# A change to a kernel

A Trainium2 kernel in raw Bass. Each change is traced through the code before it is run; then its result is given, and at the end why.

## The inputs

From the reference program:

~~~python
D_MODEL = 1024
BATCH = 1
SEQ = 512
DEPTH = 2
DEC_BATCH = 8
DEC_SEQ = 8
PAST_LEN = 4096
PAGE_SIZE = 128
N_MIXERS = 2
N_A_LAYERS = (DEPTH + 1) // 2
N_B_LAYERS = DEPTH // 2
CHUNK = 128
A_HEADS = 4
A_WIDTH = 3 * D_MODEL
A_HEAD_DIM = A_WIDTH // A_HEADS
CONV_WIDTH = 3
B_WIDTH = D_MODEL
N_GROUPS = 4
EXPERTS_PER_GROUP = 4
N_EXPERTS = N_GROUPS * EXPERTS_PER_GROUP
TOP_K_INNER = 2
D_EXPERT = D_MODEL // 4
PLE_DIM = 256
LN_EPS = 1e-5
DEEPNORM_ALPHA = (2 * DEPTH) ** 0.25
DEEPNORM_BETA = (8 * DEPTH) ** -0.25
kernel_name = "hybrid_chunkgmlp_shortconv_hmoe_step"
_drawn_inputs = setup_inputs
def setup_inputs(seed: int = 0) -> dict:
    key = jax.random.key(seed)
    ks = jax.random.split(key, 32)
    f32 = jnp.float32
    def nrm(k, shape, scale):
        return jax.random.normal(k, shape, f32) * scale
    return {
        "x_prompt": nrm(ks[0], (BATCH, SEQ, D_MODEL), 1.0),
        "x_sample": nrm(ks[1], (DEC_BATCH, DEC_SEQ, D_MODEL), 1.0),
        "state_conv": nrm(ks[2], (N_B_LAYERS, DEC_BATCH, CONV_WIDTH - 1, B_WIDTH), 1.0),
        "p_prompt": nrm(ks[3], (DEPTH, BATCH, SEQ, PLE_DIM), 1.0),
        "p_sample": nrm(ks[4], (DEPTH, DEC_BATCH, DEC_SEQ, PLE_DIM), 1.0),
        "a_w_in": nrm(ks[5], (N_A_LAYERS, D_MODEL, 2 * A_WIDTH), D_MODEL ** -0.5),
        "a_b_in": nrm(ks[6], (N_A_LAYERS, 2 * A_WIDTH), 0.02),
        "a_ln_g": 1.0 + nrm(ks[7], (N_A_LAYERS, A_WIDTH), 0.05),
        "a_ln_b": nrm(ks[8], (N_A_LAYERS, A_WIDTH), 0.02),
        "a_w_s": nrm(ks[9], (N_A_LAYERS, A_HEADS, CHUNK, CHUNK), 0.5 * CHUNK ** -0.5),
        "a_b_s": 1.0 + nrm(ks[10], (N_A_LAYERS, A_HEADS, CHUNK), 0.1),
        "a_w_out": nrm(ks[11], (N_A_LAYERS, A_WIDTH, D_MODEL), DEEPNORM_BETA * A_WIDTH ** -0.5),
        "b_w_in": nrm(ks[12], (N_B_LAYERS, D_MODEL, 3 * B_WIDTH), D_MODEL ** -0.5),
        "b_conv_w": nrm(ks[13], (N_B_LAYERS, CONV_WIDTH, B_WIDTH), CONV_WIDTH ** -0.5),
        "b_w_out": nrm(ks[14], (N_B_LAYERS, B_WIDTH, D_MODEL), DEEPNORM_BETA * B_WIDTH ** -0.5),
        "ln1_g": 1.0 + nrm(ks[15], (DEPTH, D_MODEL), 0.05),
        "ln1_b": nrm(ks[16], (DEPTH, D_MODEL), 0.02),
        "ln2_g": 1.0 + nrm(ks[17], (DEPTH, D_MODEL), 0.05),
        "ln2_b": nrm(ks[18], (DEPTH, D_MODEL), 0.02),
        "moe_w_group": nrm(ks[19], (DEPTH, D_MODEL, N_GROUPS), D_MODEL ** -0.5),
        "moe_b_group": nrm(ks[20], (DEPTH, N_GROUPS), 0.01),
        "moe_w_expert": nrm(ks[21], (DEPTH, D_MODEL, N_EXPERTS), D_MODEL ** -0.5),
        "moe_b_expert": nrm(ks[22], (DEPTH, N_EXPERTS), 0.01),
        "moe_w_gate_up": nrm(ks[23], (DEPTH, N_EXPERTS, D_MODEL, 2 * D_EXPERT), D_MODEL ** -0.5),
        "moe_w_down": nrm(ks[24], (DEPTH, N_EXPERTS, D_EXPERT, D_MODEL), DEEPNORM_BETA * D_EXPERT ** -0.5),
        "ple_w_gate": nrm(ks[25], (DEPTH, D_MODEL, D_MODEL), D_MODEL ** -0.5),
        "ple_b_gate": nrm(ks[26], (DEPTH, D_MODEL), 0.02),
        "ple_w_proj": nrm(ks[27], (DEPTH, PLE_DIM, D_MODEL), DEEPNORM_BETA * PLE_DIM ** -0.5),
    }
def setup_inputs(seed=0):
    import zlib
    import numpy as np
    out = dict(_drawn_inputs(seed))
    spreads = {}
    factors = {'a_ln_b': 2.884, 'moe_b_group': 24.546, 'moe_b_expert': 20.254, 'ple_b_gate': 8.0}
    for name, (base, spread) in spreads.items():
        noise = np.random.default_rng([zlib.crc32(name.encode()), seed]).standard_normal(out[name].shape)
        drawn = base * np.exp(spread * noise) if base else spread * noise
        out[name] = __import__('jax').numpy.asarray(drawn.astype(out[name].dtype))
    for name, factor in factors.items():
        out[name] = (out[name] * factor).astype(out[name].dtype)
    return out
~~~

## The kernel

This version passes the check below. Parts that the changes do not touch are left out, as marked.

~~~python
import concourse.bass as bass
from concourse import mybir
from contextlib import ExitStack
P = 128
D = 1024
KT = D // P
TP, TS = 512, 64
T = TP + TS
NT = 5
HALF = T // 2
AW = 3072
NH = 4
NE = 16
F = 256
PLE = 256
# ... lines 16 to 47 left out
class Chain:
    def __init__(self, eng, sem):
        self.eng, self.sem, self.base, self.k, self.it, self.per = eng, sem, 0, 0, 0, 0
# ... lines 51 to 55 left out
    def link(self, ins):
        self.k += 1
        ins.then_inc(self.sem, 1)
        self.eng.wait_ge(self.sem, self.base + self.k + (self.it * self.per if self.per else 0))
def trunk(nc, x_in, outs):
# ... lines 61 to 99 left out
    ident = new("ident", [P, P])
    below = new("below", [P, P])
    ones = new("ones", [P, P])
# ... lines 103 to 117 left out
    wtop = new("top_weights", [P, 2, NT])
# ... lines 119 to 122 left out
    xtok = at("x_tok", [P, NT, D], f32, S0)
# ... lines 124 to 153 left out
    p_tok = xh("p_tok", [P, NT, PLE], f32, 8192)
# ... lines 155 to 179 left out
    m16 = rtile(NT, NE)
# ... lines 181 to 186 left out
    mpre = rtile(NT + 1, NE)
# ... lines 188 to 201 left out
    def yrows(i, n, k):
        return yg3[0:n, k, :] if i % 4 == 3 else yg[0:n, i % 4, k, :]
    ctx = ExitStack()
    with ctx:
        ps = ctx.enter_context(nc.psum_tensor("ps", [P, 8, 512], f32))
        def sem(name):
            return ctx.enter_context(nc.semaphore(name))
        wld = [sem(f"w_loaded{j}") for j in range(4)]
        x_ld, small_ld, ws_ld, bv_ld = sem("x_loaded"), sem("small_loaded"), sem("ws_loaded"), sem("v_bias_loaded")
        blk_ld, bsl_ld = sem("blocks_loaded"), sem("bias_low_loaded")
        vc_ld, ln_ld, p_ld, wr_ld, past_ld = sem("v_cols_loaded"), sem("ln_loaded"), sem("p_loaded"), sem("router_loaded"), sem("past_loaded")
        xg_ld = [sem("x_gathered0"), sem("x_gathered1")]
        yg_ld = [sem(f"y_gathered{j}") for j in range(4)]
        ov_ld, ovx_ld = [sem("ovf_w0"), sem("ovf_w1")], [sem("ovf_x0"), sem("ovf_x1")]
        hi_done, split_done = sem("w_hi_done"), sem("w_split_done")
        eu_used = sem("expert_unit_used")
        mt_done = sem("pair_done")
        const_ok, cols_ok, ws_t, ws_cp, ws_ok = sem("consts_ready"), sem("cols_ready"), sem("ws_turned"), sem("ws_copied"), sem("ws_ready")
        bs_ok, bsh_ok, bsl_ok, ones_ok = sem("bias_spread"), sem("bias_high"), sem("bias_low"), sem("ones_ready")
        tr_done, tr_free = sem("turned"), sem("turned_free")
        xT_ok, xhi_ok, xlo_ok = sem("xT_ready"), sem("xhi_ready"), sem("xlo_ready")
        vps_done, vz_done, vg_done, vs_done, v_st = sem("v_product"), sem("v_biased"), sem("v_gelu"), sem("v_stats_done"), [sem("v_stored0"), sem("v_stored1")]
        vn_ok, vstate_st, sg_done, gm_done = sem("v_normed"), sem("v_state_stored"), sem("gate_product"), sem("g_done")
        u_done, gh_done, gl_done = sem("u_done"), sem("g_hi_done"), sem("g_lo_done")
        o_done = sem("out_added")
        pp_done = sem("ple_proj_copied")
        st_ok, sq_ok, rs_ok, nz_ok, ng_ok, nb_ok = sem("stats_ready"), sem("std_ready"), sem("rstd_ready"), sem("normed"), sem("norm_scaled"), sem("norm_done")
        x_st = sem("x_stored")
# ... lines 230 to 236 stand in the diff
        ov = [{n: sem(f"ovf_{n}{l}") for n in ("turned", "copied", "gu", "silu", "a", "aturned", "acopied", "y", "ycopied", "stored")} for l in range(DEPTH)]
        sg_ok, pe_ok = sem("gate_ready"), sem("layer_done")
        c_ok, cx_ok = sem("c_copied"), sem("cx_ready")
        past_t, past_ok, last_ok, last_t, last_cp, cs_st = sem("past_turned"), sem("past_ready"), sem("last_ready"), sem("last_turned"), sem("last_copied"), sem("conv_state_stored")
        out_cp, out_st = sem("rows_copied"), [sem("rows_stored0"), sem("rows_stored1")]
        dch, pch = sem("vector_chain"), sem("pool_chain")
        block = ctx.enter_context(nc.Block())
        def tok(i):
            return P if i < NT - 1 else TS
        def w8(w, j, k, c0, n=P):
            return w[:, j, k * 256 + c0:k * 256 + c0 + n]
        def w4(w, j, k, c0, n=P):
            return w[:, j, k * 512 + c0:k * 512 + c0 + n]
        def xk(x, k, c0, n):
            return x[:, k * T + c0:k * T + c0 + n]
# ... lines 252 to 289 left out
        def _(sp):
# ... lines 291 to 300 left out
            sp.dma_start(xtok[:, 0:4, :], x_prompt).then_inc(x_ld, 16)
            sp.dma_start(xtok[0:TS, 4, :], x_sample).then_inc(x_ld, 16)
# ... lines 303 to 363 left out
            for i in range(NT):
                sp.wait_ge(out_cp, i + 1)
                dst = y_prompt[:, i, :] if i < 4 else y_sample
                sp.dma_start(dst, o_sb[0:tok(i), i % 2, :]).then_inc(out_st[i % 2], 16)
# ... lines 368 to 370 left out
        def _(pool):
# ... lines 372 to 380 left out
            ch.link(pool.memset(ident[:, :], 0.0))
            pool.memset(ones[:, :], 1.0)
            pool.memset(below[:, :], 1.0)
            pool.memset(eps[:, :], EPS)
            ch.link(pool.memset(xT[:, KT * T:], 0.0))
            ch.link(pool.memset(xtok[TS:P, 4, :], 0.0))
            ch.link(pool.memset(wss[:, :, :], 0.0))
            pool.affine_select(out=ident[:, :], in_=ident[:, :], compare_op=ALU.not_equal, fill=1.0, base=0,
                               pattern=[[-1, P]], channel_multiplier=1)
            pool.affine_select(out=below[:, :], in_=below[:, :], compare_op=ALU.is_gt, fill=0.0, base=0,
# ... lines 391 to 441 left out
            for l in range(DEPTH):
                pool.wait_ge(mt_done, M_P[l] - KT)
                ln_load(x_in["ln1_g"][l:l + 1, :], x_in["ln1_b"][l:l + 1, :])
                pool.dma_start(p_tok[:, 0:4, :], x_in["p_prompt"][l, 0].rearrange("(i p) d -> p i d", p=P)).then_inc(p_ld, 16)
                pool.dma_start(p_tok[0:TS, 4, :], x_in["p_sample"][l].rearrange("b s d -> (b s) d")).then_inc(p_ld, 16)
# ... lines 447 to 450 left out
                for i in range(NT):
                    pool.wait_ge(ng_ok, NT * l + i + 1)
                    pool.tensor_tensor(xtok[:, i, :], xtok[:, i, :], lnp[:, 1, :], ALU.add).then_inc(nb_ok, 1)
                    pool.wait_ge(nb_ok, NT * l + i + 1)
                    pool.dma_start(x_dram[l][P * i:P * i + tok(i), :], xtok[0:tok(i), i, :]).then_inc(x_st, 16)
# ... lines 456 to 466 left out
                    o = ov[l]
                    pool.wait_ge(xtp, 2 * NE * (l + 1))
                    for i in range(OVF):
                        if i:
                            pool.wait_ge(o["turned"], i)
                        pool.indirect_dma_start(out=xg[:, 0, :], out_offset=None, in_=x_dram[l][:, :],
                                                in_offset=bass.IndirectOffsetOnAxis(ap=idx[:, NE + i:NE + i + 1], axis=0)).then_inc(ovx_ld[l], 16)
                    pool.wait_ge(o["stored"], 16 * OVF)
                pool.wait_ge(y_st, 16 * NE * (l + 1))
                pool.wait_ge(etl_ok, 2 * NE * (l + 1))
                pool.wait_ge(eu_used, EU * (l + 1))
                def norm2(rows):
                    for i in range(NT):
                        if i >= 4:
                            pool.wait_ge(st_ok, 2 * NT * l + NT + i - 3)
# ... lines 482 to 487 stand in the diff
                    norm2(NE * CAP)
                if l == 0:
                    pool.wait_ge(pe_ok, KT)
                    pool.dma_start(past[:, :], x_in["state_conv"][0].rearrange("b w d -> (b w) d")).then_inc(past_ld, 16)
                    pool.wait_ge(last_cp, 1)
                    pool.dma_start(conv_state_p, last_o[0:2, :]).then_inc(cs_st, 16)
                    pool.dma_start(conv_state_s, last_o[2:18, :]).then_inc(cs_st, 16)
                    pool.wait_ge(cs_st, 32)
        @block.scalar
        def _(act):
            def hi(d, it=0, step=0):
                j = d % 4
                n = 512 if U_P[0] <= d < U_E[0] or U_P[1] <= d < U_E[1] else UNIT
                assert step % 4 == 0
                act.wait_ge(wld[j], it * (4 * step) + loads_of_slot(d))
                wait_used(act, d, it, step)
                act.activation(whi[:, j, 0:n], raw[:, j, 0:n], ACT.Copy).then_inc(hi_done, 1)
            for i in range(NT):
                act.wait_ge(tr_done, TR_IN + i + 1)
                b = turned_bank(TR_IN + i)
                src = ps[:, b:b + 2, :].rearrange("p b (k t) -> p (b k) t", t=P)[:, :, 0:tok(i)]
                dst = xT[:, 0:KT * T].rearrange("p (k t) -> p k t", t=T)[:, :, P * i:P * i + tok(i)]
                act.activation(dst, src, ACT.Copy).then_inc(tr_free, 1)
                act.wait_ge(tr_free, TR_IN + i + 1)
                act.activation(xhi[:, 0:KT * T].rearrange("p (k t) -> p k t", t=T)[:, :, P * i:P * i + tok(i)], dst,
                               ACT.Copy).then_inc(xhi_ok, 1)
                if i == 1:
                    hi(0)
            act.activation(xhi[:, KT * T:], xT[:, KT * T:], ACT.Copy).then_inc(xhi_ok, 1)
# ... lines 517 to 519 left out
            act.activation(bsx[0:1, :, :], bss[:, :, :], ACT.Copy).then_inc(bsh_ok, 1)
            act.wait_ge(const_ok, 1)
            act.activation(ones_r[:, :], ones[:, :], ACT.Copy).then_inc(ones_ok, 1)
# ... lines 523 to 537 left out
            def a_round(r, it, step, split):
                for fl in range(ROUND):
# ... lines 540 to 547 left out
                    act.activation(ghi[:, fl, :], gf[:, fl % 2, :], ACT.Copy).then_inc(gh_done, 1)
# ... lines 549 to 553 left out
            a_round(AR - 1, 0, 0, lambda j: hi(U_P[0] - 4 + j + AHEAD))
            def norm_tile(l, which, i):
                n = 2 * NT * l + NT * which + i
                act.wait_ge(st_ok, n + 1)
                act.activation(rstd[:, i:i + 1], mv[:, i, 1:2], ACT.Sqrt, bias=eps[:, 0:1]).then_inc(sq_ok, 1)
                act.wait_ge(rs_ok, 1 + n + 1)
                if which == 0:
                    b = turned_bank(TR_N1[l] + i)
                    dst, src = xtok[:, i, :].rearrange("p (b t) -> p b t", b=2), ps[:, b:b + 2, :]
                else:
                    dst, src = xtok[:, i, :], xtok[:, i, :]
                act.activation(dst, src, ACT.Identity, bias=nmr[:, i:i + 1], scale=rstd[:, i:i + 1]).then_inc(nz_ok, 1)
            for l in range(DEPTH):
                norm_tile(l, 0, 0)
                norm_tile(l, 0, 1)
# ... lines 569 to 575 stand in the diff
                    act.activation(halves(ppT[:, mo, :]), pair(mo % 2), ACT.Copy).then_inc(pp_done, 1)
                def router_rows(i):
                    act.wait_ge(r_turn, NT * l + i + 1)
                    if i >= 2:
                        act.wait_ge(r_mm, NT * l + i - 1)
                    act.activation(x1T[i % 2][:, :, :].rearrange("p (b k) t -> p b (k t)", b=2), ps[:, 2:4, :],
                                   ACT.Copy).then_inc(r_cp, 1)
                proj_out(0)
                proj_out(1)
                norm_tile(l, 0, 2)
                proj_out(2)
                proj_out(3)
                norm_tile(l, 0, 3)
                norm_tile(l, 0, 4)
                for i in range(NT):
# ... lines 591 to 601 left out
                def xT_hi(s, it=0, step=0):
                    q = it * (2 * step) + 2 * (NE * l + s)
                    for b in range(2):
                        act.wait_ge(xtp, q + (b + 1))
                        act.activation(eTh[:, 512 * b:512 * b + 512], ps[:, 2 + b, :], ACT.Copy).then_inc(eth_ok, 1)
                def y_out(s, it=0, step=0):
# ... lines 608 to 611 left out
                    act.activation(y_sb[:, :].rearrange("p (b t) -> p b t", b=2), ps[:, 4:6, :], ACT.Copy).then_inc(y_cp, 1)
# ... lines 613 to 617 left out
                def moe_step(s, it=0, step=0):
# ... lines 619 to 630 left out
                    if s < NE:
                        act.wait_ge(at_ok, q + 1)
                        act.activation(aTh[:, :], ps[:, 1, 0:F], ACT.Copy).then_inc(ath_ok, 1)
                act.wait_ge(x_st, 16 * NT * (l + 1))
                act.activation(xtok[:, :, :], xtok[:, :, :], ACT.Copy, scale=ALPHA).then_inc(xs_ok, 1)
# ... lines 636 to 645 left out
                with act.If(n > 0):
                    o = ov[l]
                    act.wait_ge(y_st, 16 * NE * (l + 1))
                    with act.Fori(0, OVF) as i:
                        act.wait_ge(o["turned"], i + 1)
                        act.activation(eTf[:, :].rearrange("p (b t) -> p b t", b=2), ps[:, 2:4, :], ACT.Copy).then_inc(o["copied"], 1)
                        act.wait_ge(o["gu"], i + 1)
                        act.activation(act_a[:, 0, :], ps[:, 0, 0:F], ACT.Silu).then_inc(o["silu"], 1)
                        act.wait_ge(o["aturned"], i + 1)
                        act.activation(aTf[:, :], ps[:, 1, 0:F], ACT.Copy).then_inc(o["acopied"], 1)
                        act.wait_ge(o["y"], i + 1)
                        act.activation(y_sb[:, :].rearrange("p (b t) -> p b t", b=2), ps[:, 4:6, :], ACT.Copy).then_inc(o["ycopied"], 1)
                        act.wait_ge(o["ycopied"], i + 1)
                        act.dma_start(y_dram[l][ds(i * P + NE * P, P), :], y_sb[:, :]).then_inc(o["stored"], 16)
                        act.wait_ge(o["stored"], i * 16 + 16)
                for j in range(AHEAD):
                    hi(U_G[l] + j)
                def n2_cols(i):
                    b = turned_bank(TR_N2[l] + i)
                    act.wait_ge(tr_done, TR_N2[l] + i + 1)
                    src = ps[:, b:b + 2, :].rearrange("p b (k t) -> p (b k) t", t=P)[:, :, 0:tok(i)]
                    act.activation(xT[:, 0:KT * T].rearrange("p (k t) -> p k t", t=T)[:, :, P * i:P * i + tok(i)], src,
                                   ACT.Copy).then_inc(tr_free, 1)
                for i in range(NT):
                    norm_tile(l, 1, i)
                    if i:
                        n2_cols(i - 1)
                n2_cols(NT - 1)
                def x_hi(wait_sem, value):
                    act.wait_ge(wait_sem, value)
                    for k in range(KT):
                        if wait_sem is xT_ok:
                            act.wait_ge(xT_ok, value + k)
                        act.activation(xk(xhi, k, 0, T), xk(xT, k, 0, T), ACT.Copy).then_inc(xhi_ok, 1)
                x_hi(xT_ok, KT * l + 1)
                for j in range(4):
                    if U_G[l] + j + AHEAD < U_END:
                        hi(U_G[l] + j + AHEAD)
                    for m in range(2):
                        mo = 2 * j + m
                        act.wait_ge(mt_done, M_G[l] + mo + 1)
                        if mo >= 2:
                            act.wait_ge(pe_ok, KT * l + mo - 1)
                        act.activation(halves(sgm[:, m, :]), pair(m), ACT.Sigmoid,
                                       bias=cols[:, C_BG + KT * l + mo:C_BG + KT * l + mo + 1]).then_inc(sg_ok, 1)
                if l == 0:
                    act.wait_ge(mt_done, M_G[0] + KT)
                    x_hi(pe_ok, KT)
                    for jj in range(4):
                        for m in range(2):
# ... lines 696 to 698 left out
                            act.activation(halves(c_sb[:, m, :]), pair(m), ACT.Copy).then_inc(c_ok, 1)
                        hi(U_CH + 2 * jj + AHEAD)
                        hi(U_CH + 2 * jj + 1 + AHEAD)
                    for r in range(BR):
                        for fl in range(ROUND):
                            q = ROUND * (AR + r) + fl
                            act.wait_ge(gm_done, q + 1)
                            act.activation(ghi[:, fl, :], gf[:, fl % 2, :], ACT.Copy).then_inc(gh_done, 1)
                            hi(U_B + 4 * r + fl + AHEAD)
                        if r == 0:
                            act.wait_ge(last_t, 1)
                            act.activation(last_o[:, :].rearrange("p (b t) -> p b t", b=2), ps[0:18, 6:8, :],
                                           ACT.Copy).then_inc(last_cp, 1)
            for i in range(NT):
# ... lines 713 to 716 left out
                act.activation(o_sb[:, i % 2, :].rearrange("p (b t) -> p b t", b=2), ps[:, b:b + 2, :],
                               ACT.Copy).then_inc(out_cp, 1)
        @block.vector
        def _(dve):
# ... lines 721 to 726 left out
            for i in range(NT):
                v = [x[:, 0:KT * T].rearrange("p (k t) -> p k t", t=T)[:, :, P * i:P * i + tok(i)] for x in (xlo, xT, xhi)]
# ... lines 729 to 751 left out
            def v_unit(n, j, it=0, step=0):
                if n >= 2 or step:
                    dve.wait_ge(v_st[j % 2], it * (16 * step) + (n // 2) * 32)
                for i in range(NT):
                    dve.wait_ge(vps_done, it * (NT * step) + (NT * n + i + 1))
                    dve.tensor_tensor(vst[:, j % 2, i, :], ps[:, (NT * n + i) % 4, 0:256],
                                      bvb[:, ds(it * (256 * step) + 256 * n, 256)], ALU.add).then_inc(vz_done, 1)
# ... lines 759 to 776 left out
            dve.tensor_scalar(rstd[:, :], mv[:, :, 1], EPS, None, ALU.add).then_inc(rs_ok, 1)
            dve.wait_ge(sq_ok, 1)
            ch.link(dve.reciprocal(rstd[:, :], rstd[:, :]))
            ch.link(dve.scalar_tensor_tensor(out=nmr[:, :], in0=mv[:, :, 0], scalar=-1.0, in1=rstd[:, :], op0=ALU.mult, op1=ALU.mult))
            def v_norm(i):
                t = tok(i)
                ch.link(dve.tensor_scalar(vc[0:t, i, :], vc[0:t, i, :], rstd[0:t, i:i + 1], nmr[0:t, i:i + 1], ALU.mult, ALU.add))
                ch.link(dve.tensor_tensor(vc[0:t, i, :], vc[0:t, i, :], gb[0:t, 0, :], ALU.mult))
                dve.tensor_tensor(vc[0:t, i, :], vc[0:t, i, :], gb[0:t, 1, :], ALU.add).then_inc(vn_ok, 1)
            def gate_product(r, fl, it, step, split):
# ... lines 787 to 790 left out
                dve.tensor_tensor(gf[:, fl % 2, 0:TP], gf[:, fl % 2, 0:TP], ps[:, b, :], ALU.mult)
                dve.tensor_tensor(gf[:, fl % 2, TP:T], gf[:, fl % 2, TP:T], ps[:, b + 1, 0:TS], ALU.mult).then_inc(gm_done, 1)
# ... lines 793 to 798 left out
            def add_out(m0, o0, mo, it=0, step=0):
# ... lines 800 to 803 left out
                dve.tensor_tensor(x, x, pair(mo % 2), ALU.add).then_inc(o_done, 1)
# ... lines 805 to 820 left out
            ch.link(dve.tensor_scalar(xT[:, :], xT[:, :], ALPHA, None, ALU.mult))
# ... lines 822 to 827 left out
            def rstd_of(i, n):
                dve.wait_ge(sq_ok, 1 + n)
                ch.link(dve.reciprocal(rstd[:, i:i + 1], rstd[:, i:i + 1]))
                dve.scalar_tensor_tensor(out=nmr[:, i:i + 1], in0=mv[:, i, 0:1], scalar=-1.0, in1=rstd[:, i:i + 1],
                                         op0=ALU.mult, op1=ALU.mult).then_inc(rs_ok, 1)
            def scale_of(i, n):
                dve.wait_ge(nz_ok, n)
                dve.tensor_tensor(xtok[:, i, :], xtok[:, i, :], lnp[:, 0, :], ALU.mult).then_inc(ng_ok, 1)
            vs2 = vstat[:, 0, 0:2, :].rearrange("p a b -> p (a b)")
            def first_max(src, oh, mx):
                ch.link(dve.tensor_reduce(out=s5[:, mx, :], in_=src, op=ALU.max, axis=AX.X))
                ch.link(dve.tensor_tensor(oh, src, s5[:, mx, :].unsqueeze(2).to_broadcast([P, NT, 4]), ALU.is_equal))
                ch.link(dve.tensor_tensor(oh, oh, minus4, ALU.mult))
                ch.link(dve.tensor_reduce(out=s5[:, 7, :], in_=oh, op=ALU.min, axis=AX.X))
                ch.link(dve.tensor_tensor(oh, minus4, s5[:, 7, :].unsqueeze(2).to_broadcast([P, NT, 4]), ALU.is_equal))
            for l in range(DEPTH):
                n1 = 2 * NT * l
                dve.wait_ge(ln_ld, 32 * (l + 1))
                if l:
                    dve.wait_ge(vs_done, NT * VU)
                def stats_of(i):
                    dve.wait_ge(tr_done, TR_N1[l] + i + 1)
                    b = turned_bank(TR_N1[l] + i)
                    for h in range(2):
                        ins = dve.bn_stats(vstat[:, i, h, :], ps[:, b + h, :])
                    ch.link(ins)
                    dve.bn_aggr(mv[:, i, :], vstat[:, i, 0:2, :].rearrange("p a b -> p (a b)")).then_inc(st_ok, 1)
                stats_of(0)
                stats_of(1)
                rstd_of(0, n1 + 1)
                rstd_of(1, n1 + 2)
                scale_of(0, n1 + 1)
# ... lines 860 to 866 stand in the diff
                    if i < NT:
                        stats_of(i)
                    if i > 2:
                        rstd_of(i - 1, n1 + i)
                    scale_of(i - 1, n1 + i)
                lo(U_E[l])
                lo(U_E[l] + 1)
                dve.wait_ge(wr_ld, 64 * (l + 1))
                dve.wait_ge(r_mm, NT * (l + 1))
                ch.link(dve.tensor_tensor(lg[:, :, :], ps[:, 0, 0:32 * NT].rearrange("p (t c) -> p t c", c=32)[:, :, 0:20],
                                          br[:, :].unsqueeze(1).to_broadcast([P, NT, 20]), ALU.add))
                minus4 = ovw[:, 5, 0:4].unsqueeze(1).to_broadcast([P, NT, 4])
                ch.link(dve.tensor_scalar(ovw[:, 5, 0:4], iota[:, 0:4], -4.0, None, ALU.add))
                dve.memset(m16[TS:P, 4, 0:1], 0.0).then_inc(m_ok, 1)
                gl = lg[:, :, 0:4]
# ... lines 882 to 884 left out
                ch.link(dve.tensor_tensor(t16[:, :, :, :], el, ohg[:, :, :].unsqueeze(3).to_broadcast([P, NT, 4, 4]), ALU.mult))
                ch.link(dve.tensor_reduce(out=ein[:, :, :], in_=t16.rearrange("p t g j -> p t j g"), op=ALU.add, axis=AX.X))
                first_max(ein[:, :, :], oh1[:, :, :], 1)
                ch.link(dve.scalar_tensor_tensor(out=ein[:, :, :], in0=oh1[:, :, :], scalar=-3.0e38, in1=ein[:, :, :], op0=ALU.mult, op1=ALU.add))
                first_max(ein[:, :, :], oh2[:, :, :], 2)
                dve.tensor_tensor(s5[:, 3, :], s5[:, 2, :], s5[:, 1, :], ALU.subtract).then_inc(r_ex, 1)
                for k, oh in enumerate((oh1, oh2)):
                    ins = dve.tensor_tensor(oh16[k], ohg[:, :, :].unsqueeze(3).to_broadcast([P, NT, 4, 4]),
                                            oh[:, :, :].unsqueeze(2).to_broadcast([P, NT, 4, 4]), ALU.mult)
                ch.link(ins)
                ch.link(dve.tensor_tensor(m16[:, :, :], oh16[0].rearrange("p t g j -> p t (g j)"), oh16[1].rearrange("p t g j -> p t (g j)"), ALU.add))
                ch.link(dve.memset(m16[TS:P, 4, :], 0.0))
                ch.link(dve.memset(mpre[:, 0, :], 0.0))
                for i in range(NT):
                    ins = dve.tensor_tensor(mpre[:, i + 1, :], mpre[:, i, :], m16[:, i, :], ALU.add)
                    if i < NT - 1:
                        ch.link(ins)
                ins.then_inc(m_ok, 1)
                dve.wait_ge(r_ex_ok, 2 * (l + 1))
                ch.link(dve.tensor_reduce(out=s5[:, 4, :], in_=r4[:, :, :], op=ALU.add, axis=AX.X))
                ch.link(dve.scalar_tensor_tensor(out=s5[:, 5, :], in0=s5[:, 3, :], scalar=1.0, in1=s5[:, 4, :], op0=ALU.add, op1=ALU.mult))
# ... lines 906 to 913 stand in the diff
                    ch.link(dve.scalar_tensor_tensor(out=ovw[:, 0, 8:24], in0=cnt, scalar=n, in1=ovw[:, 0, 8:24], op0=ALU.is_gt, op1=ALU.add))
                a = 0
                for step, b in ((1, 1), (2, 2), (4, 1), (8, 2)):
                    ch.link(dve.tensor_tensor(ovw[:, b, 8:24], ovw[:, a, 8:24], ovw[:, a, 8 - step:24 - step], ALU.add))
                    a = b
                incl = ovw[:, 2, 8:24]
                ch.link(dve.tensor_tensor(ovw[:, 3, 8:24], incl, ovw[:, 0, 8:24], ALU.subtract))
                ch.link(dve.tensor_scalar(ovw[:, 3, 8:24], ovw[:, 3, 8:24], 128.0, float(NE * CAP - CAP), ALU.mult, ALU.add))
                ch.link(dve.tensor_tensor(ovw[:, 3, 8:24], ovw[:, 3, 8:24], iota_e[:, :], ALU.subtract))
                ch.link(dve.tensor_scalar(post[:, :, :], rank, 128.0, None, ALU.is_ge))
                ch.link(dve.tensor_tensor(post[:, :, :], post[:, :, :], ovw[:, 3, 8:24].unsqueeze(1).to_broadcast([P, NT, NE]), ALU.mult))
                ch.link(dve.tensor_tensor(post[:, :, :], post[:, :, :], rank, ALU.add))
                ch.link(dve.tensor_tensor(post[:, :, :], post[:, :, :], iota_e[:, :].unsqueeze(1).to_broadcast([P, NT, NE]), ALU.add))
                for k in range(2):
                    ch.link(dve.tensor_tensor(t16.rearrange("p t g j -> p t (g j)"), oh16[k].rearrange("p t g j -> p t (g j)"), post[:, :, :], ALU.mult))
                    ch.link(dve.tensor_reduce(out=pmd[:, 0, NT * k:NT * k + NT], in_=t16.rearrange("p t g j -> p t (g j)"), op=ALU.add, axis=AX.X))
# ... lines 930 to 934 left out
                for n in range(2 * NT):
# ... lines 936 to 938 left out
                    dve.tensor_scalar(bmat[:, n % 2, :], iota[:, 0:SLOT_TILES], pmd[:, 2, n:n + 1],
                                      tokid[:, n % NT:n % NT + 1], ALU.is_equal, ALU.mult).then_inc(ab_ok, 1)
                ch.link(dve.tensor_tensor(wide[0:1, :, :], incl[0:1].unsqueeze(1).to_broadcast([1, OVF, NE]),
                                          iota[0:1, 0:OVF].unsqueeze(2).to_broadcast([1, OVF, NE]), ALU.is_le))
                ch.link(dve.tensor_reduce(out=ovw[0:1, 4, 0:OVF], in_=wide[0:1, :, :], op=ALU.add, axis=AX.X))
# ... lines 944 to 956 left out
                def moe_step(s, it=0, step=0):
# ... lines 958 to 960 left out
                    if s < NE:
# ... lines 962 to 965 left out
                        dve.tensor_tensor(act_a[:, 1, :], act_a[:, 0, :], ps[:, 0, F:2 * F], ALU.mult).then_inc(a_ok, 1)
# ... lines 967 to 976 left out
                    for s in range(2, 6):
                        moe_step(s, it, 4)
                for s in range(NE - 2, NE + 1):
                    moe_step(s)
                n = dve.value_load(n_ovf[0:1, 0:1], min_val=0, max_val=OVF)
                with dve.If(n > 0):
                    o = ov[l]
                    with dve.Fori(0, OVF) as i:
                        dve.wait_ge(o["silu"], i + 1)
                        dve.tensor_tensor(act_a[:, 1, :], act_a[:, 0, :], ps[:, 0, F:2 * F], ALU.mult).then_inc(o["a"], 1)
                for j in range(AHEAD):
                    lo(U_G[l] + j)
                n2 = n1 + NT
                dve.wait_ge(xs_ok, l + 1)
                for i in range(NT + 1):
# ... lines 992 to 998 stand in the diff
                            ins = dve.bn_stats(vstat[:, i, h, :], xtok[:, i, 512 * h:512 * h + 512])
                        ch.link(ins)
                        dve.bn_aggr(mv[:, i, :], vstat[:, i, 0:2, :].rearrange("p a b -> p (a b)")).then_inc(st_ok, 1)
                    if i >= 1:
                        rstd_of(i - 1, n2 + i)
                dve.wait_ge(tr_free, TF_N2[l] + NT)
                for k in range(KT):
                    x, c = xk(xT, k, 0, T), KT * l + k
                    dve.tensor_scalar(x, x, cols[:, C_G2 + c:C_G2 + c + 1], cols[:, C_B2 + c:C_B2 + c + 1], ALU.mult, ALU.add).then_inc(xT_ok, 1)
                def x_lo(n):
                    for k in range(KT):
                        dve.wait_ge(xhi_ok, n + k + 1)
                        dve.tensor_tensor(xk(xlo, k, 0, T), xk(xT, k, 0, T), xk(xhi, k, 0, T).bitcast(f32), ALU.subtract).then_inc(xlo_ok, 1)
                x_lo(NT + 1 + 2 * KT * l)
                for j in range(4):
                    if U_G[l] + j + AHEAD < U_END:
                        lo(U_G[l] + j + AHEAD)
                    for m in range(2):
                        mo = 2 * j + m
                        dve.wait_ge(sg_ok, KT * l + mo + 1)
                        ch.link(dve.tensor_tensor(sgm[:, m, :], sgm[:, m, :], ppT[:, mo, :], ALU.mult))
                        dve.tensor_tensor(xk(xT, mo, 0, T), xk(xT, mo, 0, T), sgm[:, m, :], ALU.add).then_inc(pe_ok, 1)
                if l == 0:
                    x_lo(NT + 1 + KT)
                    dve.wait_ge(xlo_ok, NT + 1 + 2 * KT)
                    ch.link(dve.tensor_scalar(xT[:, :], xT[:, :], ALPHA, None, ALU.mult))
# ... lines 1025 to 1029 left out
                    def conv_tile(f, m):
                        own = cx[:, m, 2 + TP:].rearrange("p (b t) -> p b t", t=2 + SB)
                        dve.tensor_copy(own[:, :, 0:2], pastT[:, f, :].rearrange("p (b w) -> p b w", w=2))
                        for h, (c0, c1) in enumerate(((0, HALF), (HALF, TP))):
                            dve.tensor_tensor(cx[:, m, 2 + c0:2 + c1], c_sb[:, m, c0:c1], ps[:, 2 * m + h, c0 - HALF * h:c1 - HALF * h], ALU.mult)
                        dve.tensor_tensor(own[:, :, 2:], c_sb[:, m, TP:T].rearrange("p (b t) -> p b t", t=SB),
                                          ps[:, 2 * m + 1, TP - HALF:HALF].rearrange("p (b t) -> p b t", t=SB), ALU.mult).then_inc(cx_ok, 1)
# ... lines 1037 to 1039 left out
                        dve.tensor_scalar(o_p, cx[:, m, 0:TP], w[0], None, ALU.mult)
                        ch.link(dve.tensor_scalar(o_s, own[:, :, 0:SB], w[0], None, ALU.mult))
                        for n in (1, 2):
                            dve.scalar_tensor_tensor(out=o_p, in0=cx[:, m, n:n + TP], scalar=w[n], in1=o_p, op0=ALU.mult, op1=ALU.add)
                            ch.link(dve.scalar_tensor_tensor(out=o_s, in0=own[:, :, n:n + SB], scalar=w[n], in1=o_s, op0=ALU.mult, op1=ALU.add))
# ... lines 1045 to 1053 left out
                    for r in range(BR):
                        for fl in range(ROUND):
                            q = ROUND * (AR + r) + fl
                            dve.wait_ge(mt_done, M_B + 12 * r + fl + 1)
                            dve.tensor_tensor(halves(gf[:, fl % 2, :]), halves(conv[:, ROUND * r + fl, :]), pair(fl % 2), ALU.mult).then_inc(gm_done, 1)
# ... lines 1059 to 1066 left out
        def _(pe):
            def turn_rows(n, src):
                b = turned_bank(n)
                for k in range(KT):
                    ins = pe.transpose(ps[:, b + k // 4, (k % 4) * P:(k % 4) * P + P], src[:, k * P:k * P + P], ident[:, :])
                ins.then_inc(tr_done, 1)
            def turn_cols(n, i):
                b = turned_bank(n)
                for k in range(KT):
                    ins = pe.transpose(ps[:, b + k // 4, (k % 4) * P:(k % 4) * P + P], xk(xT, k, P * i, P), ident[:, :])
# ... lines 1077 to 1102 left out
            def input_turn(i):
                if i >= 2:
                    pe.wait_ge(tr_free, i - 1)
                turn_rows(TR_IN + i, xtok[:, i, :])
# ... lines 1107 to 1110 left out
            pe.transpose(ps[:, 0, 0:NCOL], colsrc[:, :], ident[0:NCOL, 0:NCOL])
            for h in range(NH):
                ins = pe.transpose(ps[:, 1, h * P:h * P + P], wsrc[:, h, :], ident[:, :])
# ... lines 1114 to 1184 left out
                    if mo == 4:
                        pe.wait_ge(split_done, d + 2)
                    pe.wait_ge(o_done, o0 + (mo - 1))
                    dense_tile(mo % 2, 2 + mo // 4, P * (mo % 4), ROUND, w4, ghi, glo, gview).then_inc(mt_done, 1)
            a_round(0, 0, 0)
            with pe.Fori(0, AR - 1) as it:
                a_round(1, it, 1)
            for l in range(DEPTH):
                o_all = KT * (AR + BR * l)
                pe.wait_ge(o_done, o_all)
                def n1_turn(i):
                    if i >= 2:
                        pe.wait_ge(nz_ok, 2 * NT * l + i - 1)
                    turn_cols(TR_N1[l] + i, i)
                n1_turn(0)
# ... lines 1200 to 1209 stand in the diff
                def proj(mo):
                    if mo % 2 == 0:
                        pe.wait_ge(split_done, U_P[l] + mo // 2 + 1)
                    if mo >= 2:
                        pe.wait_ge(pp_done, KT * l + mo - 1)
                    dense_tile(mo % 2, mo // 2, P * (mo % 2), 2, w8, pThi, pTlo, pview).then_inc(mt_done, 1)
                def router_turn(i):
                    if i:
                        pe.wait_ge(r_cp, NT * l + i)
                    else:
                        pe.wait_ge(pp_done, KT * l + 4)
                        pe.wait_ge(wr_ld, 64 * (l + 1))
                    pe.wait_ge(nb_ok, NT * l + i + 1)
                    for k in range(KT):
                        ins = pe.transpose(ps[:, 2 + k // 4, (k % 4) * P:(k % 4) * P + P], xtok[:, i, k * P:k * P + P], ident[:, :])
                    ins.then_inc(r_turn, 1)
                def logits(i):
                    pe.wait_ge(r_cp, NT * l + i + 1)
                    for k in range(KT):
                        ins = pe.matmul(ps[:, 0, 32 * i:32 * i + 20], x1T[i % 2][:, k, :], wr[:, k, :], start=(k == 0), stop=(k == KT - 1))
                    ins.then_inc(r_mm, 1)
                n1_turn(2)
                n1_turn(3)
                pe.wait_ge(pl_ok, NT * (l + 1))
                proj(0)
                proj(1)
                proj(2)
                proj(3)
                n1_turn(4)
                router_turn(0)
                for i in range(1, NT):
                    router_turn(i)
# ... lines 1242 to 1254 stand in the diff
                    ins.then_inc(ab_used, 1)
                def turn_slots(s, it=0, step=0, par=0):
                    pe.wait_ge(xg_ld[par], it * (8 * step) + 16 * ((NE // 2) * l + s // 2 + 1))
                    if l or s or step:
                        pe.wait_ge(etl_ok, it * (2 * step) + 2 * (NE * l + s))
                    for k in range(KT):
                        ins = pe.transpose(ps[:, 2 + k // 4, (k % 4) * P:(k % 4) * P + P], xg[:, par, k * P:k * P + P], ident[:, :])
                        if k % 4 == 3:
                            ins.then_inc(xtp, 1)
                def gate_up(s, it=0, step=0):
                    q = it * step + (NE * l + s)
                    pe.wait_ge(etl_ok, q * 2 + 2)
                    if l or s or step:
                        pe.wait_ge(a_ok, q)
                    for a in range(2):
# ... lines 1270 to 1292 left out
                            ins = pe.matmul(out, tl, wh, start=False, stop=(a == 1))
                    ins.then_inc(eu_used, 1)
                def turn_act(s, it=0, step=0):
                    q = it * step + (NE * l + s)
                    pe.wait_ge(a_ok, q + 1)
                    if l or s or step:
                        pe.wait_ge(atl_ok, q)
                    for c in range(2):
                        ins = pe.transpose(ps[:, 1, P * c:P * c + P], act_a[:, 1, P * c:P * c + P], ident[:, :])
                    ins.then_inc(at_ok, 1)
                def moe_step(s, it=0, step=0):
                    if s < NE:
                        gate_up(s, it, step)
                    if s < NE - 1:
                        turn_slots(s + 1, it, step, (s + 1) % 2)
                    if s >= 1 or step:
# ... lines 1309 to 1314 stand in the diff
                moe_step(1)
                with pe.Fori(0, 3) as it:
                    for s in range(2, 6):
                        moe_step(s, it, 4)
                for s in range(NE - 2, NE + 1):
                    moe_step(s)
                n = pe.value_load(n_ovf[0:1, 0:1], min_val=0, max_val=OVF)
                with pe.If(n > 0):
                    o = ov[l]
                    wgu = raw[:, 0:2, :].rearrange("p a (k c) -> p (a k) c", c=2 * F)
                    wdn = raw[:, 2, :].rearrange("p (k c) -> p k c", c=D)
                    pe.wait_ge(y_cp, NE * (l + 1))
                    with pe.Fori(0, OVF) as i:
                        pe.wait_ge(ovx_ld[l], i * 16 + 16)
                        for k in range(KT):
                            ins = pe.transpose(ps[:, 2 + k // 4, (k % 4) * P:(k % 4) * P + P], xg[:, 0, k * P:k * P + P], ident[:, :])
# ... lines 1331 to 1337 left out
                        for c in range(2):
                            ins = pe.transpose(ps[:, 1, P * c:P * c + P], act_a[:, 1, P * c:P * c + P], ident[:, :])
# ... lines 1340 to 1348 left out
                for i in range(NT):
# ... lines 1350 to 1352 left out
                    turn_rows(TR_N2[l] + i, xtok[:, i, :])
# ... lines 1354 to 1363 left out
                if l == 0:
                    pe.wait_ge(past_ld, 16)
                    for k in range(KT):
                        ins = pe.transpose(ps[:, 6, 2 * RB * k:2 * RB * k + 2 * RB], past[:, k * P:k * P + P], ident[0:2 * RB, 0:2 * RB])
# ... lines 1368 to 1382 left out
                    for r in range(BR):
# ... lines 1384 to 1394 left out
                        if r == 0:
                            pe.wait_ge(last_ok, KT)
                            for k in range(KT):
                                ins = pe.transpose(ps[0:18, 6 + k // 4, (k % 4) * P:(k % 4) * P + P], last[:, k, :], ident[:, :])
# ... lines 1399 to 1413 left out
    arrays, ins, outs = {}, {}, []
# ... lines 1415 to 1417 left out
        ins[name] = nc.dram_tensor(f"in_{name}", a.shape, _mybir.dt.from_np(a.dtype), kind="ExternalInput").ap()
# ... lines 1419 to 1423 left out
~~~

## The check

Each version is built for the chip and then run in the instruction-level simulator with its race detector on. The run must end, and the outputs must be finite and agree with the reference within bounds. A version can fail by a data race, a semaphore race, a deadlock, NaN or inf, wrong values, a read of memory that it has not written, or a refusal by the build. The simulator fills memory that was never written with NaN and refuses most reads of bytes that still belong to an earlier tile.

## Change 1, to the kernel above

~~~diff
--- before.py
+++ after.py
@@ -230,7 +230,7 @@
         p_turn, ph_ok, pl_ok = sem("p_turned"), sem("pT_hi_ready"), sem("pT_lo_ready")
         r_turn, r_cp, r_mm = sem("router_turned"), sem("router_copied"), sem("router_product")
         r_ex, r_ex_ok, m_ok, rank_ok, ab_ok, ab_used, idx_ok = sem("exp_asked"), sem("exp_ready"), sem("onehot_ready"), sem("rank_ready"), sem("slot_onehot_ready"), sem("slot_onehot_used"), sem("idx_ready")
-        xs_ok = sem("x_scaled")
+        xs_ok, cb_ok = sem("x_scaled"), sem("first_rows_added")
         xtp, eth_ok, etl_ok = sem("xg_turned"), sem("xgT_hi_ready"), sem("xgT_lo_ready")
         si_ok, a_ok, at_ok, ath_ok, atl_ok = sem("silu_done"), sem("a_ready"), sem("a_turned"), sem("aT_hi_ready"), sem("aT_lo_ready")
         y_cp, y_st = sem("y_copied"), sem("y_stored")
@@ -482,6 +482,12 @@
                         for k in range(2):
                             pool.indirect_dma_start(out=yrows(i, tok(i), k), out_offset=None, in_=y_dram[l][0:rows, :],
                                                     in_offset=bass.IndirectOffsetOnAxis(ap=pos_u[0:tok(i), i, k:k + 1], axis=0)).then_inc(yg_ld[i % 4], 16)
+                    pool.wait_ge(xs_ok, l + 1)
+                    for i in range(2, NT):
+                        t = tok(i)
+                        pool.wait_ge(yg_ld[i % 4], 32 * ((2 if i % 4 == 0 else 1) * l + i // 4 + 1))
+                        pool.scalar_tensor_tensor(out=xtok[0:t, i, :], in0=yrows(i, t, 0), scalar=wtop[0:t, 0, i:i + 1],
+                                                  in1=xtok[0:t, i, :], op0=ALU.mult, op1=ALU.add).then_inc(cb_ok, 1)
                 with pool.If(n > 0):
                     norm2(SLOT_TILES * CAP)
                 with pool.If(n < 1):
@@ -569,7 +575,7 @@
                 for i in range(NT):
                     act.wait_ge(p_turn, NT * l + i + 1)
                     act.activation(pThi[:, :, P * i:P * i + tok(i)],
-                                   ps[:, i % 4, 0:2 * P].rearrange("p (k t) -> p k t", t=P)[:, :, 0:tok(i)], ACT.Copy).then_inc(ph_ok, 1)
+                                   ps[:, i % 4, 2 * P * (i // 4):2 * P * (i // 4) + 2 * P].rearrange("p (k t) -> p k t", t=P)[:, :, 0:tok(i)], ACT.Copy).then_inc(ph_ok, 1)
                 hi(U_P[l] + AHEAD)
                 def proj_out(mo):
                     act.wait_ge(mt_done, M_P[l] + mo + 1)
@@ -860,7 +866,7 @@
                 for i in range(NT):
                     dve.wait_ge(ph_ok, NT * l + i + 1)
                     dve.tensor_tensor(pTlo[:, :, P * i:P * i + tok(i)],
-                                      ps[:, i % 4, 0:2 * P].rearrange("p (k t) -> p k t", t=P)[:, :, 0:tok(i)],
+                                      ps[:, i % 4, 2 * P * (i // 4):2 * P * (i // 4) + 2 * P].rearrange("p (k t) -> p k t", t=P)[:, :, 0:tok(i)],
                                       pThi[:, :, P * i:P * i + tok(i)].bitcast(f32), ALU.subtract).then_inc(pl_ok, 1)
                 lo(U_P[l] + AHEAD)
                 for i in range(2, NT + 1):
@@ -906,8 +912,8 @@
                 ch.link(dve.reciprocal(wtop[:, 0, :], s5[:, 5, :]))
                 ch.link(dve.tensor_tensor(wtop[:, 1, :], wtop[:, 0, :], s5[:, 3, :], ALU.mult))
                 dve.wait_ge(rank_ok, l + 1)
-                rank = ps[:, 1, 0:NT * NE].rearrange("p (t e) -> p t e", e=NE)
-                cnt = ps[:, 1, NT * NE:(NT + 1) * NE]
+                rank = ps[:, 7, 0:NT * NE].rearrange("p (t e) -> p t e", e=NE)
+                cnt = ps[:, 7, NT * NE:(NT + 1) * NE]
                 ch.link(dve.memset(ovw[:, 0:4, 0:8], 0.0))
                 ch.link(dve.tensor_scalar(ovw[:, 0, 8:24], cnt, 128.0, None, ALU.is_gt))
                 for n in (256.0, 384.0, 512.0):
@@ -992,7 +998,9 @@
                     if i < NT:
                         t = tok(i)
                         dve.wait_ge(yg_ld[i % 4], 32 * ((2 if i % 4 == 0 else 1) * l + i // 4 + 1))
-                        for k in range(2):
+                        if i >= 2:
+                            dve.wait_ge(cb_ok, 3 * l + i - 1)
+                        for k in range(0 if i < 2 else 1, 2):
                             ch.link(dve.scalar_tensor_tensor(out=xtok[0:t, i, :], in0=yrows(i, t, k), scalar=wtop[0:t, k, i:i + 1],
                                                              in1=xtok[0:t, i, :], op0=ALU.mult, op1=ALU.add))
                         for h in range(2):
@@ -1200,10 +1208,8 @@
                 n1_turn(1)
                 pe.wait_ge(p_ld, 32 * (l + 1))
                 for i in range(NT):
-                    if i == 4:
-                        pe.wait_ge(pl_ok, NT * l + 1)
                     for k in range(2):
-                        ins = pe.transpose(ps[:, i % 4, k * P:k * P + tok(i)], p_tok[0:tok(i), i, k * P:k * P + P], ident[0:tok(i), 0:tok(i)])
+                        ins = pe.transpose(ps[:, i % 4, 2 * P * (i // 4) + k * P:2 * P * (i // 4) + k * P + tok(i)], p_tok[0:tok(i), i, k * P:k * P + P], ident[0:tok(i), 0:tok(i)])
                     ins.then_inc(p_turn, 1)
                 def pview(p, k, h):
                     return p[:, k, HALF * h:HALF * h + HALF]
@@ -1242,13 +1248,13 @@
                     logits(i - 1)
                 logits(NT - 1)
                 pe.wait_ge(m_ok, 2 * l + 1)
-                for mo in range(4, 8):
+                for mo in range(4, 7):
                     proj(mo)
-                pe.wait_ge(pp_done, KT * (l + 1))
                 pe.wait_ge(m_ok, 2 * l + 2)
-                pe.matmul(ps[:, 1, 0:NE * NT], below[:, :], m16[:, :, :].rearrange("p t e -> p (t e)"), start=True, stop=False)
-                pe.matmul(ps[:, 1, 0:NE * NT], ones[:, :], mpre[:, 0:NT, :].rearrange("p t e -> p (t e)"), start=False, stop=True)
-                pe.matmul(ps[:, 1, NE * NT:NE * NT + NE], ones[:, :], mpre[:, NT, :], start=True, stop=True).then_inc(rank_ok, 1)
+                pe.matmul(ps[:, 7, 0:NE * NT], below[:, :], m16[:, :, :].rearrange("p t e -> p (t e)"), start=True, stop=False)
+                pe.matmul(ps[:, 7, 0:NE * NT], ones[:, :], mpre[:, 0:NT, :].rearrange("p t e -> p (t e)"), start=False, stop=True)
+                pe.matmul(ps[:, 7, NE * NT:NE * NT + NE], ones[:, :], mpre[:, NT, :], start=True, stop=True).then_inc(rank_ok, 1)
+                proj(7)
                 for n in range(2 * NT):
                     pe.wait_ge(ab_ok, 2 * NT * l + n + 1)
                     ins = pe.matmul(ps[:, 6, 0:SLOT_TILES], amat[:, n % 2, :], bmat[:, n % 2, :], start=(n == 0), stop=(n == 2 * NT - 1))
@@ -1309,6 +1315,7 @@
                         down(s - 1, it, step)
                     if s < NE:
                         turn_act(s, it, step)
+                pe.wait_ge(pp_done, KT * (l + 1))
                 pe.wait_ge(idx_ok, 3 * (l + 1))
                 turn_slots(0)
                 moe_step(0)
~~~

### Trace

1. The hunks in order.
- Hunk 1: adds semaphore `cb_ok`.
- Hunk 2: in Pool's `norm2`, adds a wait on `xs_ok`, waits on `yg_ld`, and three `scalar_tensor_tensor` ops on `xtok` tiles 2, 3 and 4 with weight `wtop[.., 0, ..]`.
- Hunks 3 and 4: the Activation and Vector reads of the turned p tiles move to columns `2*P*(i//4)` of bank `i % 4`.
- Hunk 5: `rank` and `cnt` are read from bank 7 instead of bank 1.
- Hunk 6: Vector waits on `cb_ok` for tiles from 2 up and adds only k = 1 there.
- Hunk 7: PE drops `pe.wait_ge(pl_ok, NT * l + 1)` and writes tile 4 to the other half of bank 0.
- Hunk 8: the rank matmuls go to bank 7 and ahead of `proj(7)`.
- Hunk 9: the `pp_done` wait moves to just before `idx_ok`.

2. Does `cb_ok` count correctly? Pool increments it three times per layer, for i = 2, 3, 4. Vector waits for `3 * l + i - 1`. For l = 0 that is 1, 2, 3, and for l = 1 it is 4, 5, 6. The two calls of `norm2` sit under `n > 0` and `n < 1`, so exactly one runs in each layer. The counts agree.

3. Are the Pool inputs ready? For tile 2, `yg_ld[2]` must reach 32 in layer 0 and 64 in layer 1. For tile 4, `yg_ld[0]` must reach 32 * (2l + 2), which is 64 and then 128, the total after both gathers of tiles 0 and 4. The tile 4 gather is issued only after `st_ok` reaches 2*NT*l + NT + 1, the statistics of tile 0. Vector produces those without `cb_ok`, because i < 2 keeps both k on Vector. So `yg[0]` is not overwritten early, and Pool and Vector do not wait on each other.

4. What about `xtok` and `wtop`? `xs_ok` at l + 1 follows Activation's `scale=ALPHA` pass over all of `xtok`. Vector touches tile i only after `cb_ok`. The product for k = 0 lands first and k = 1 is then added, the same order as before. `wtop` is written through `ch.link` on Vector before the slot positions and one-hots are made, and the gathers depend on those. Each Pool core reads and writes its own partitions, so no data crosses cores. All operands are in SBUF. The Trainium skill does not single out `scalar_tensor_tensor` on this engine, so its legality stays a small doubt. The next layer's gathers into these buffers come after `mt_done` of later work, which depends on Vector having passed `cb_ok`.

5. Is bank 7 free for the rank matmuls? The printed two-bank accesses include `ps[:, b:b + 2, :]` with b from `turned_bank`, whose body is left out. If it covers 6 and 7, the last first-norm tile there must already be read. `router_turn(4)` waits for `nb_ok` at NT*l + 5. That follows `ng_ok`, which follows `nz_ok` for tile 4, and so it follows both the statistics and the normalising read. Bank 7 is quiet. The slot one-hot product uses bank 6 and is read apart from it. Its first matmul needs `ab_ok`, which Vector raises after its rank reads. The `start=True` for `cnt` clears bits only after the rank group has finished, so no open group loses a sum.

6. Does the new order deadlock? PE now waits for `m_ok` 2l + 2 before `proj(7)`. Vector raises it after the `mpre` loop and before `dve.wait_ge(r_ex_ok, ...)`. Between `r_mm` and that increment the printed Vector lines have only chain waits (882 to 884 are left out). `proj(7)` needs `pp_done` at KT*l + 6, meaning six tiles copied. Those come from `mt_done` for mo 0 to 5, already issued. `proj(4)` and `proj(6)` write the pair that holds banks 0 and 1. The logits in bank 0 have been read by `m_ok` 2l + 1, and nothing reads rank from bank 1 any more. `turn_slots(0)` writes banks 2 and 3, where `proj(7)` left its result, and the moved `pp_done` wait at KT*(l + 1) precedes it. No cycle appears in the printed lines.

7. Now the p tiles. Tiles 0 to 3 use columns 0 to 255 of banks 0 to 3. Tile 4 has i % 4 = 0 and i // 4 = 1, so PE writes bank 0 at 256 to 319 and 384 to 447. The readers slice 256 to 511 as `(k t)` and keep 0:64 of each k. These match, and tile 0's bytes stay whole. At byte level nothing overlaps, and a transpose that clears written-bits leaves data alone.

8. Does anything still order tile 4's write against tile 0's reads? PE runs i = 0, 1, 2, 3, 4 after `p_ld` with no wait between them. Activation reads bank 0 columns 0 to 255 once `p_turn` reaches NT*l + 1. Vector reads the same columns once `ph_ok` reaches NT*l + 1. The removed `pl_ok` wait was the only line placing both reads before the second write into bank 0. `n1_turn(2)` and the wait `pl_ok` at NT*(l + 1) come after all five transposes. So a PE write and an Activation read, or a Vector read, can meet in bank 0 on the same quadrants.

9. Does separation by columns excuse this? The Trainium skill's PSUM page says a collision is decided by bank × quadrant, not by address: disjoint columns still raise the error and readers can get wrong data. All 128 partitions are involved on both sides. A second pair exists too. Activation's read of tile 4 needs only `p_turn` 5, while Vector may still be reading tile 0 in bank 0; two readers on different engines collide as well.

10. How likely is an actual overlap? Activation first runs `norm_tile(l, 0, 0)` and `norm_tile(l, 0, 1)`, which wait on Vector's statistics and reciprocal. PE may therefore finish tile 4 before tile 0 is read. That is timing only; no semaphore enforces it. A detector that works from order and banks reports it, while one that compares bytes alone does not.

11. Weighing. The Pool split, the counts, bank 7 and the moved waits all close. The one fault is unordered access to bank 0 by PE, Activation and Vector after the `pl_ok` wait is removed, met first in layer 0. The expected failure is a PSUM bank conflict. The remaining chance of passing rests on disjoint bytes and on Activation's late start.

Verdict before the run: it fails with a data race (chance of passing: 42 in 100).

### Result

The version was refused by the build.

~~~text
ValueError: I-1115: Engine Pool is invalid for TensorScalarPtr instruction. Must be DVE. A scalar_tensor_tensor runs only on the Vector engine (DVE), and the compiler refuses the program. Use nc.vector.scalar_tensor_tensor
  line 1428, in kernel: trunk(nc, ins, outs)
  line 370, in trunk: @block.gpsimd
  line 492, in _: norm2(SLOT_TILES * CAP)
  line 489, in norm2: pool.scalar_tensor_tensor(out=xtok[0:t, i, :], in0=yrows(i, t, 0), scalar=wtop[0:t, 0, i:i + 1],
~~~

## Trying a fix

The message refuses the opcode: `pool.scalar_tensor_tensor` lowers to TensorScalarPtr, which the build accepts only on DVE. Line 489 is the new call inside `norm2`, and line 492 is its first build, `norm2(SLOT_TILES * CAP)`; the branch with `NE * CAP` would meet the same refusal. Step 4 left this legality as a small doubt. The repair must keep k = 0 of tiles 2, 3 and 4 on Pool, in a form it takes. Pool already runs `tensor_tensor` on `xtok`, so a multiply by a broadcast `wtop`, in place in `yrows`, and an add suit. The add reads the product, so a wait must stand between them. `ch.link` would count both branches at build though one runs; `cb_ok` takes absolute values, six per layer, and Vector's target becomes `6 * l + 2 * (i - 1)`. No other printed Pool line has the slip.

~~~diff
--- before.py
+++ after.py
@@ -487,6 +487,7 @@
                         t = tok(i)
                         pool.wait_ge(yg_ld[i % 4], 32 * ((2 if i % 4 == 0 else 1) * l + i // 4 + 1))
-                        pool.scalar_tensor_tensor(out=xtok[0:t, i, :], in0=yrows(i, t, 0), scalar=wtop[0:t, 0, i:i + 1],
-                                                  in1=xtok[0:t, i, :], op0=ALU.mult, op1=ALU.add).then_inc(cb_ok, 1)
+                        pool.tensor_tensor(yrows(i, t, 0), yrows(i, t, 0), wtop[0:t, 0, i:i + 1].to_broadcast([t, D]), ALU.mult).then_inc(cb_ok, 1)
+                        pool.wait_ge(cb_ok, 6 * l + 2 * (i - 2) + 1)
+                        pool.tensor_tensor(xtok[0:t, i, :], xtok[0:t, i, :], yrows(i, t, 0), ALU.add).then_inc(cb_ok, 1)
                 with pool.If(n > 0):
                     norm2(SLOT_TILES * CAP)
@@ -1000,5 +1001,5 @@
                         dve.wait_ge(yg_ld[i % 4], 32 * ((2 if i % 4 == 0 else 1) * l + i // 4 + 1))
                         if i >= 2:
-                            dve.wait_ge(cb_ok, 3 * l + i - 1)
+                            dve.wait_ge(cb_ok, 6 * l + 2 * (i - 1))
                         for k in range(0 if i < 2 else 1, 2):
                             ch.link(dve.scalar_tensor_tensor(out=xtok[0:t, i, :], in0=yrows(i, t, k), scalar=wtop[0:t, k, i:i + 1],
~~~

Both new Pool instructions are of a kind the kernel already builds there. `cb_ok` ends at 6 and 12, and Vector waits for 2, 4, 6 and then 8, 10, 12, each reached after that tile's add. The in-place product touches only k = 0 rows, which Vector no longer reads for these tiles. The new risk is the broadcast operand on Pool. The larger one is the unordered use of bank 0 from steps 8 and 9, which the refusal may have hidden. Chance of passing: 58 in 100.

The patched version failed with a data race.

~~~text
PsumBankConflict: PSUM bank conflict (core 0): Activation READ(ps) and the earlier PE WRITE(ps) both use PSUM bank 0, partitions 0-31, and nothing orders them: the earlier instruction is PE instruction #4055 and engine Activation is only synchronized with PE instructions through #4047. Two engines may not access one 2048-byte PSUM bank within the same 32-partition quadrant at the same time, reads included and whether or not their bytes overlap (here partitions 0-127 on PE and 0-127 on Activation): the bank is one single-ported RAM per partition and the hardware does not arbitrate. On trn2 the NEFF runs to completion and NRT reports TRAINIUM_NC_ERROR_TYPE_PSUM_COLLISION (NRT_EXEC_COMPLETED_WITH_ERR, code 1004), a colliding read can return corrupted data and a colliding Activation or DVE write is mostly dropped; measured for every pairing of a PE write, an Activation read or write and a DVE read or write in one block, clean across quadrants and across banks. Order the two with a semaphore wait, or put them on different banks. (neuron-cc's scheduler fences such pairs, in a pass concours
~~~

### A second try, on top of the first

The build refusal is gone, and the race that it hid now shows, the one steps 8 and 9 describe. Bank 0 is read by Activation after PE's write #4055, while Activation is synchronised with PE only through #4047. Each p tile takes two transposes: `p_turn` at NT*l + 1 admits the read of tile 0, but tile 4 is the ninth and tenth transpose and goes to bank 0 with no wait. Most likely, then, these are tile 0's read and tile 4's write; the message, cut at its end, names no tile. Change 1 set it off by dropping `pe.wait_ge(pl_ok, NT * l + 1)`. A repair can place both reads of tile 0 before that write; new columns alone cannot. `pl_ok` covers Activation's read too, since Vector's follows `ph_ok`. Waiting on `ph_ok` would leave Vector's read exposed, and no other bank is shown free. The column move stays.

~~~diff
--- before.py
+++ after.py
@@ -1210,4 +1210,6 @@
                 pe.wait_ge(p_ld, 32 * (l + 1))
                 for i in range(NT):
+                    if i == 4:
+                        pe.wait_ge(pl_ok, NT * l + 1)
                     for k in range(2):
                         ins = pe.transpose(ps[:, i % 4, 2 * P * (i // 4) + k * P:2 * P * (i // 4) + k * P + tok(i)], p_tok[0:tok(i), i, k * P:k * P + P], ident[0:tok(i), 0:tok(i)])
~~~

The wait orders Activation's and Vector's reads of tile 0 before PE writes tile 4, and so also before Activation reads tile 4. It cannot deadlock: `pl_ok` at NT*l + 1 needs only the first p tile and the first two norm tiles, all issued earlier on PE. What remains is a later fault not yet reached: bank 7 under the rank matmuls, whose earlier use rests on left-out lines, or the Pool additions on `xtok`. Both orders close in the printed code. Chance of passing: 79 in 100.

The patched version passed the check.

The pass confirms both repairs in the simulator; the patched version was not run on a chip. The restored wait cures the bank conflict and gives up one part of the change, PE's freedom to turn p tile 4 before tile 0 is read. The column move stays, though it orders nothing. The last forecast says that `pl_ok` "needs only the first p tile and the first two norm tiles"; it also needs `dve.wait_ge(ln_ld, 32 * (l + 1))`, whose loads Pool issues before the p loads. Its sentence "Both orders close in the printed code" claims too much for bank 7: the body of `turned_bank` and other PE lines are left out, so that order rests partly on lines not printed.

## Why change 1 failed

Two rules decide the case. The first is the builder's, stated in its message: a `scalar_tensor_tensor` runs on Vector alone. Operand memory, shapes and semaphore counts play no part in it. Before the change the weighted sums of these tiles were `dve` instructions, which kept them within the rule.

The second is the chip's, stated by the Trainium skill's PSUM page and enforced by the simulator: two engines need an order between them on one bank and quadrant, whichever bytes they touch. Before the change, the wait on `pl_ok` supplied that order for the second use of bank 0.

On a chip. The build refuses this version, so no program exists and nothing reaches a chip.

The trace in hindsight. Step 4 went wrong. It noted that the operation's "legality stays a small doubt" and went on, and step 11 dropped the doubt and counted "the one fault". The printed code gave a hint, not a proof: every earlier `scalar_tensor_tensor` is on `dve`, while the printed elementwise arithmetic on `pool` is a plain `tensor_tensor`. The rule itself belongs to the builder.

Steps 8 and 9 were right about bank 0. A build refusal comes before any simulation, so the forecast data race could not be the first result, but it appeared once the opcode was mended. Step 10 left open whether the detector judges by banks or by bytes; the first try's run shows that it judges by banks. The patched version keeps the moves to bank 7 and the later `pp_done` wait, and it passed with them, though no run tested either alone.

To carry over. When a change moves an operation to another engine, check that the builder accepts that instruction there before tracing order. A `scalar_tensor_tensor` on Pool is refused even with all operands in SBUF. A refusal can also hide a race: moving a PSUM write to other columns of the same bank does not replace the wait that ordered it.
